# A change to a kernel

A Trainium2 kernel in Tile. Each change is traced through the code before it is run; then its result is given, and at the end why.

## The inputs

From the reference program:

~~~python
D_MODEL = 1024
BATCH = 1
SEQ = 1024
DEPTH = 1
CHUNK = 64
BAND_CHUNKS = 9
ATTN_HEADS = 8
HEAD_DIM = 64
ATTN_WIDTH = ATTN_HEADS * HEAD_DIM
POOL_WINDOWS = (2, 4, 8, 16)
POOL_GROUPS = len(POOL_WINDOWS)
POOL_WIDTH = D_MODEL // 2
POOL_GROUP_DIM = POOL_WIDTH // POOL_GROUPS
MAX_REL_DIST = 256
N_REL = 2 * MAX_REL_DIST + 1
D_FF = 2816
CONV_WIDTH = 3
N_BRANCH = 2
IN_WIDTH = 3 * ATTN_WIDTH + POOL_WIDTH + N_BRANCH * D_MODEL
EPS = 1e-6
kernel_name = "hybrid_chunk_attn_pool_sandwich"
_drawn_inputs = setup_inputs
def setup_inputs(seed: int = 0) -> dict:
    key = jax.random.key(seed)
    ks = jax.random.split(key, 20)
    f32 = jnp.float32
    def nrm(k, shape, s):
        return jax.random.normal(k, shape, f32) * s
    return {
        "x": jax.random.normal(ks[0], (BATCH, SEQ, D_MODEL), f32),
        "norm_mix_pre": 1.0 + nrm(ks[1], (DEPTH, D_MODEL), 0.05),
        "w_in": nrm(ks[2], (DEPTH, D_MODEL, IN_WIDTH), D_MODEL ** -0.5),
        "b_gate": nrm(ks[3], (DEPTH, N_BRANCH * D_MODEL), 0.01),
        "rel_bias": nrm(ks[4], (DEPTH, ATTN_HEADS, N_REL), 0.1),
        "w_attn_out": nrm(ks[5], (DEPTH, ATTN_WIDTH, D_MODEL), ATTN_WIDTH ** -0.5),
        "w_pool_group": nrm(ks[6], (DEPTH, POOL_GROUPS, POOL_GROUP_DIM, POOL_GROUP_DIM), POOL_GROUP_DIM ** -0.5),
        "pool_scale": 1.0 + nrm(ks[7], (DEPTH, POOL_WIDTH), 0.1),
        "w_pool_out": nrm(ks[8], (DEPTH, POOL_WIDTH, D_MODEL), POOL_WIDTH ** -0.5),
        "w_o": nrm(ks[9], (DEPTH, D_MODEL, D_MODEL), D_MODEL ** -0.5),
        "norm_mix_post": 1.0 + nrm(ks[10], (DEPTH, D_MODEL), 0.05),
        "norm_ffn_pre": 1.0 + nrm(ks[11], (DEPTH, D_MODEL), 0.05),
        "w_up": nrm(ks[12], (DEPTH, D_MODEL, 2 * D_FF), D_MODEL ** -0.5),
        "conv_w": nrm(ks[13], (DEPTH, CONV_WIDTH, 2 * D_FF), CONV_WIDTH ** -0.5),
        "conv_b": nrm(ks[14], (DEPTH, 2 * D_FF), 0.01),
        "w_down": nrm(ks[15], (DEPTH, D_FF, D_MODEL), D_FF ** -0.5),
        "norm_ffn_post": 1.0 + nrm(ks[16], (DEPTH, D_MODEL), 0.05),
    }
def setup_inputs(seed=0):
    import zlib
    import numpy as np
    out = dict(_drawn_inputs(seed))
    spreads = {}
    factors = {'b_gate': 8.0, 'rel_bias': 6.42, 'conv_b': 7.049}
    for name, (base, spread) in spreads.items():
        noise = np.random.default_rng([zlib.crc32(name.encode()), seed]).standard_normal(out[name].shape)
        drawn = base * np.exp(spread * noise) if base else spread * noise
        out[name] = __import__('jax').numpy.asarray(drawn.astype(out[name].dtype))
    for name, factor in factors.items():
        out[name] = (out[name] * factor).astype(out[name].dtype)
    return out
~~~

## The kernel

This version passes the check below.

~~~python
from contextlib import ExitStack
import numpy as np
import concourse.bass as bass
import concourse.tile as tile
from concourse import mybir
from concourse._compat import with_exitstack
from concourse.masks import make_identity
F32 = mybir.dt.float32
F32R = mybir.dt.float32r
AF = mybir.ActivationFunctionType
ALU = mybir.AluOpType
PSUM = bass.MemoryType.PSUM
DRAM = bass.MemoryType.DRAM
P = 128
S = 1024
D = 1024
H = 8
DH = 64
DFF = 2816
NG = DFF // P
POOL_WINDOWS = (2, 4, 8, 16)
EPS = 1e-6
C_GPRE = 0
C_BGATE = 8
C_PSCALE = 24
C_CB = 28
C_CW = 72
C_INV = 204
NCOL = 220
IN_PAIRS = (
    [(12, 13), (14, 15)]
    + [(0, 4), (1, 5), (2, 6), (3, 7)]
    + [(8, 9), (10, 11)]
    + [(16 + m, 24 + m) for m in range(8)]
)
@with_exitstack
def trunk(ctx, tc, xq, xn, w_in, cols, bias, w_ao, w_pg, w_po, w_o, gpost, w_up, w_dn, out):
    nc = tc.nc
    A, V, G = nc.scalar, nc.vector, nc.gpsimd
    const = ctx.enter_context(tc.tile_pool(name="const", bufs=1))
    rawp = ctx.enter_context(tc.tile_pool(name="rawp", bufs=5))
    wsp = ctx.enter_context(tc.tile_pool(name="wsp", bufs=5))
    dram = ctx.enter_context(tc.tile_pool(name="dram", bufs=1, space=DRAM))
    qk_d = dram.tile([4, 2, P, S], F32, name="qk_d")
    v_d = dram.tile([4, P, S], F32, name="v_d")
    sig_d = dram.tile([16, P, S], F32, name="sig_d")
    mx_d = dram.tile([4, P, S], F32, name="mx_d")
    tb_d = dram.tile([8, P, S], F32, name="tb_d")
    x1_d = dram.tile([8, P, D], F32, name="x1_d")
    g_d = dram.tile([NG, P, S], F32, name="g_d")
    cv = const.tile([P, NCOL], F32, name="cv")
    ident = const.tile([P, P], F32, name="ident")
    def raw_tile(name):
        return rawp.tile([P, 2048], F32, tag="raw", name=name)
    def split(hi, lo, src):
        A.copy(hi, src)
        V.tensor_tensor(lo, src, hi.bitcast(F32), ALU.subtract)
    def mm3(ps, wh, wl, xh, xl, start, stop):
        n = len(wh)
        for i in range(n):
            for p, (a, b) in enumerate(((wh, xh), (wh, xl), (wl, xh))):
                nc.tensor.matmul(
                    ps, a[i], b[i],
                    start=start and i == 0 and p == 0,
                    stop=stop and i == n - 1 and p == 2,
                    skip_group_check=True,
                )
    def split_w(src, name):
        wh = wsp.tile([P, 4, P], F32R, tag="wh", name=f"wh_{name}")
        wl = wsp.tile([P, 4, P], F32R, tag="wl", name=f"wl_{name}")
        split(wh, wl, src)
        return wh, wl
    def build_T(pool, q):
        T = {}
        def sp(name, src):
            hi = pool.tile([P, 4, 512], F32R, tag=f"{name}h", name=f"{name}h")
            lo = pool.tile([P, 4, 512], F32R, tag=f"{name}l", name=f"{name}l")
            for c in range(2):
                split(hi[:, 2 * c:2 * c + 2], lo[:, 2 * c:2 * c + 2], src[:, 2 * c:2 * c + 2])
            T[name] = (hi, lo)
        def sub(o, a, b, eng):
            for c in range(2):
                s = slice(2 * c, 2 * c + 2)
                eng.tensor_tensor(o[:, s], a[:, s], b[:, s], ALU.subtract)
        b11, b12, b21, b22 = q[0, 0], q[0, 1], q[1, 0], q[1, 1]
        sp("B11", b11)
        sub(b11, b12, b11, V)
        sp("T1", b11)
        sub(b12, b22, b12, V)
        sub(b11, b22, b11, V)
        sp("T2", b11)
        sp("B22", b22)
        sp("T3", b12)
        sp("B21", b21)
        sub(b21, b21, b11, V)
        sp("T4", b21)
        return T
    def strassen(raw, T, psp, tmp, name, evict):
        w = raw.rearrange("p (f q k c) -> p f q k c", f=2, q=2, k=4)
        w11, w12, w21, w22 = w[:, 0, 0], w[:, 0, 1], w[:, 1, 0], w[:, 1, 1]
        def st(n):
            return tmp.tile([P, 4, P], F32, tag="S", name=f"{n}_{name}", bufs=6)
        def pt(n):
            return tmp.tile([P, 512], F32, tag="pp", name=f"{n}_{name}", bufs=5)
        s1, s2, s3, s4 = st("s1"), st("s2"), st("s3"), st("s4")
        G.tensor_tensor(s1, w21, w22, ALU.add)
        G.tensor_tensor(s2, s1, w11, ALU.subtract)
        G.tensor_tensor(s4, w12, s2, ALU.subtract)
        G.tensor_tensor(s3, w11, w21, ALU.subtract)
        X = psp.tile([P, 512], F32, tag="X", name=f"X_{name}")
        Y = psp.tile([P, 512], F32, tag="Y", name=f"Y_{name}")
        Z = psp.tile([P, 512], F32, tag="Z", name=f"Z_{name}")
        def prod(ps, wsrc, tn, start, n):
            wh, wl = split_w(wsrc, f"{n}_{name}")
            th, tl = T[tn]
            mm3(ps, [wh[:, i] for i in range(4)], [wl[:, i] for i in range(4)],
                [th[:, i] for i in range(4)], [tl[:, i] for i in range(4)], start, True)
        p1, p5, u2 = pt("p1"), pt("p5"), pt("u2")
        prod(X, w11, "B11", True, "1")
        A.copy(p1, X)
        prod(Y, s1, "T1", True, "5")
        A.copy(p5, Y)
        prod(X, s2, "T2", False, "6")
        A.copy(u2, X)
        prod(Y, s4, "B22", False, "3")
        evict(0, 1, Y, u2)
        prod(X, s3, "T3", False, "7")
        evict(1, 1, X, p5)
        prod(Z, w12, "B21", True, "2")
        evict(0, 0, Z, p1)
        prod(X, w22, "T4", False, "4")
        evict(1, 0, X, None)
    def rstd_of(r, ssq, tmp, n):
        v = tmp.tile([P, n], F32, tag="rs_v", name="rs_v")
        s = tmp.tile([P, n], F32, tag="rs_s", name="rs_s")
        a = tmp.tile([P, n], F32, tag="rs_a", name="rs_a")
        V.tensor_scalar(v, ssq, 1.0 / D, EPS, ALU.mult, ALU.add)
        A.activation(s, v, AF.Sqrt)
        V.reciprocal(r, s)
        V.tensor_tensor(a, r, r, ALU.mult)
        V.tensor_tensor(a, a, v, ALU.mult)
        V.tensor_scalar(a, a, -0.5, 1.5, ALU.mult, ALU.add)
        V.tensor_tensor(r, r, a, ALU.mult)
    with ExitStack() as ph:
        Tp = ph.enter_context(tc.tile_pool(name="Tp1", bufs=1))
        tmp = ph.enter_context(tc.tile_pool(name="tmp1", bufs=2))
        psp = ph.enter_context(tc.tile_pool(name="ps1", bufs=2, space=PSUM))
        q = {}
        for ij in ((0, 0), (0, 1), (1, 1), (1, 0)):
            t = raw_tile("xq")
            q[ij] = t.rearrange("p (k n) -> p k n", k=4)
            nc.sync.dma_start(t, xq[ij[0], ij[1]])
            if ij == (0, 0):
                nc.sync.dma_start(cv, cols)
                w0 = raw_tile("win")
                nc.sync.dma_start(w0, w_in[0])
        make_identity(nc, ident)
        ones = const.tile([P, 1], F32, name="ones")
        G.memset(ones, 1.0)
        acc = [tmp.tile([P, 512], F32, tag="pp", bufs=5, name=f"acc{j}") for j in range(2)]
        for (i, j), t in q.items():
            for k in range(4):
                if (i, j) in ((0, 0), (0, 1)) and k == 0:
                    A.activation(acc[j], t[:, k], AF.Square)
                else:
                    sq = tmp.tile([P, 512], F32, tag="pp", bufs=5, name="sq")
                    A.activation(sq, t[:, k], AF.Square)
                    G.tensor_tensor(acc[j], acc[j], sq, ALU.add)
                c = C_GPRE + 4 * i + k
                V.tensor_scalar(t[:, k], t[:, k], cv[:, c:c + 1], None, ALU.mult)
        T = build_T(Tp, q)
        ssq = psp.tile([P, 512], F32, tag="m", name="ssq")
        for b in range(8):
            nc.tensor.matmul(ssq[:, b:b + 1], acc[b // 4][:, (b % 4) * P:(b % 4 + 1) * P], ones,
                             start=True, stop=True)
        r8 = tmp.tile([P, 8], F32, tag="r8", name="r8")
        rstd_of(r8, ssq[:, 0:8], tmp, 8)
        rstd_b = tmp.tile([P, S], F32, tag="rstd_b", name="rstd_b", bufs=1)
        for j in range(2):
            rb = tmp.tile([P, 4, P], F32, tag="pp", bufs=5, name="rb")
            V.tensor_copy(rb, r8[:, 4 * j:4 * j + 4].unsqueeze(2).to_broadcast([P, 4, P]))
            rps = psp.tile([P, 512], F32, tag="m", name="rps")
            for b in range(4):
                nc.tensor.matmul(rps[:, b * P:(b + 1) * P], rb[:, b], ident, start=True, stop=True)
            A.copy(rstd_b[:, 512 * j:512 * j + 512], rps)
        def pooled_path(u, m):
            w = POOL_WINDOWS[m]
            E = 16 + S
            src = u
            step = 1
            lo = 0
            while step < w:
                dst = tmp.tile([P, E], F32, tag="o", bufs=5, name=f"pl{m}_{step}")
                lo += step
                G.tensor_tensor(dst[:, lo:], src[:, lo:], src[:, lo - step:E - step], ALU.add)
                src = dst
                step *= 2
            pd = tmp.tile([P, S], F32, tag="o", name=f"pd{m}", bufs=5)
            V.scalar_tensor_tensor(pd, src[:, 16:], 1.0 / w, u[:, 16:], ALU.mult, ALU.subtract)
            e = w - 1
            V.tensor_tensor(pd[:, :e], src[:, 16:16 + e], cv[:, C_INV:C_INV + e], ALU.mult)
            V.tensor_tensor(pd[:, :e], pd[:, :e], u[:, 16:16 + e], ALU.subtract)
            wg = tmp.tile([P, P], F32, tag="S", bufs=6, name=f"wg{m}")
            nc.sync.dma_start(wg, w_pg[m])
            wgh = wsp.tile([P, P], F32R, tag="wh", name=f"wgh{m}")
            wgl = wsp.tile([P, P], F32R, tag="wl", name=f"wgl{m}")
            split(wgh, wgl, wg)
            mo = tmp.tile([P, S], F32, tag="o", name=f"mo{m}", bufs=5)
            for j in range(2):
                ph_, pl_ = split_w(pd[:, 512 * j:512 * j + 512].rearrange("p (a b) -> p a b", a=4), "pd")
                ph_, pl_ = ph_.rearrange("p a b -> p (a b)"), pl_.rearrange("p a b -> p (a b)")
                ps = psp.tile([P, 512], F32, tag="m", name=f"mxp{m}")
                mm3(ps, [wgh], [wgl], [ph_], [pl_], True, True)
                A.activation(mo[:, 512 * j:512 * j + 512], ps, AF.Identity,
                             scale=cv[:, C_PSCALE + m:C_PSCALE + m + 1])
            nc.sync.dma_start(mx_d[m], mo)
        for pi, (f0, f1) in enumerate(IN_PAIRS):
            if pi == 0:
                raw = w0
            else:
                raw = raw_tile("win")
                nc.sync.dma_start(raw, w_in[pi])
            isu = f0 in (12, 14)
            if isu:
                ot = []
                for f in range(2):
                    u = tmp.tile([P, 16 + S], F32, tag="o", bufs=5, name=f"u{f0 + f}")
                    G.memset(u[:, :16], 0.0)
                    ot.append(u)
                dst = [u[:, 16:] for u in ot]
            else:
                ot = [tmp.tile([P, S], F32, tag="o", name=f"o{pi}_{f}", bufs=5) for f in range(2)]
                dst = ot
            def evict(f, t, ps, add, dst=dst, fb=(f0, f1)):
                ts_ = slice(512 * t, 512 * t + 512)
                d = dst[f][:, ts_]
                src = ps
                if add is not None:
                    V.tensor_tensor(d, ps, add, ALU.add)
                    src = d
                if fb[f] < 4:
                    V.scalar_tensor_tensor(d, src, DH ** -0.5, rstd_b[:, ts_], ALU.mult, ALU.mult)
                else:
                    V.tensor_tensor(d, src, rstd_b[:, ts_], ALU.mult)
                if fb[f] >= 16:
                    c = C_BGATE + fb[f] - 16
                    A.activation(d, d, AF.Sigmoid, bias=cv[:, c:c + 1])
            strassen(raw, T, psp, tmp, f"i{pi}", evict)
            for f, fb in enumerate((f0, f1)):
                if isu:
                    pooled_path(ot[f], fb - 12)
                elif fb < 8:
                    nc.sync.dma_start(qk_d[fb % 4, fb // 4], ot[f])
                elif fb < 12:
                    nc.sync.dma_start(v_d[fb - 8], ot[f])
                else:
                    nc.sync.dma_start(sig_d[fb - 16], ot[f])
    atp = ExitStack()
    ap_ = atp.enter_context(tc.tile_pool(name="atp", bufs=1, side="right"))
    ath = ap_.tile([P, 4, S], F32R, name="ath")
    atl = ap_.tile([P, 4, S], F32R, name="atl")
    sgp = atp.enter_context(tc.tile_pool(name="sgp", bufs=2, side="right"))
    def out_block(wsrc, m, xh, xl, ps_tile, name, wp):
        wr = wp.tile([P, 4, P], F32, tag="wr", name=f"wr_{name}{m}")
        nc.sync.dma_start(wr, wsrc[m])
        wh, wl = split_w(wr, f"{name}{m}")
        r = []
        for j in range(2):
            ps = ps_tile()
            s = slice(512 * j, 512 * j + 512)
            mm3(ps, [wh[:, i] for i in range(4)], [wl[:, i] for i in range(4)],
                [xh[:, i, s] for i in range(4)], [xl[:, i, s] for i in range(4)], True, True)
            r.append((s, ps))
        return r
    with ExitStack() as ph:
        atn = ph.enter_context(tc.tile_pool(name="attn", bufs=2, side="right"))
        psS = ph.enter_context(tc.tile_pool(name="psS", bufs=2, space=PSUM))
        psT = ph.enter_context(tc.tile_pool(name="psT", bufs=1, space=PSUM))
        psf = ph.enter_context(tc.tile_pool(name="psf", bufs=2, space=PSUM))
        mxh = atn.tile([P, 4, S], F32R, name="mxh", bufs=1)
        mxl = atn.tile([P, 4, S], F32R, name="mxl", bufs=1)
        PT = []
        for i in range(2):
            pth = atn.tile([P, 6, 256], F32R, name=f"pth{i}", bufs=1)
            ptl = atn.tile([P, 6, 256], F32R, name=f"ptl{i}", bufs=1)
            for t in (pth, ptl):
                G.memset(t[:, 0, 128:256].bitcast(F32), 0.0)
                G.memset(t[:, 5, 0:128].bitcast(F32), 0.0)
            PT.append((pth, ptl))
        def f_tile():
            return psf.tile([P, 512], F32, tag="f", name="f")
        def head_pair(m):
            vt = sgp.tile([P, S], F32, tag="sg", name=f"vt{m}")
            nc.sync.dma_start(vt, v_d[m])
            vv = atn.tile([P, 8, 2, 2, DH], F32R, tag="vv", name=f"vv{m}")
            for b in range(2):
                ps = f_tile()
                for i in range(4):
                    k = 4 * b + i
                    nc.tensor.transpose(ps[:, i * P:(i + 1) * P], vt[:, k * P:(k + 1) * P], ident)
                pv = ps.rearrange("p (k h d) -> p k h d", k=4, h=2)
                hi = vv[:, 4 * b:4 * b + 4, :, 0, :]
                A.copy(hi, pv)
                V.tensor_tensor(vv[:, 4 * b:4 * b + 4, :, 1, :], pv, hi.bitcast(F32), ALU.subtract)
            return vv
        def head(h, vv):
            m, e = h // 2, h % 2
            raw = raw_tile(f"qk{h}").rearrange("p (a n) -> p a n", a=2)
            for i in range(2):
                nc.sync.dma_start(raw[64 * i:64 * i + 64],
                                  qk_d[m, :, e * 64:e * 64 + 64, :].rearrange("a p n -> p a n"))
            qs = atn.tile([P, S], F32R, tag="qs", name=f"qs{h}")
            kh = atn.tile([P, S], F32R, tag="kh", name=f"kh{h}")
            kl = atn.tile([P, S], F32R, tag="kl", name=f"kl{h}")
            A.copy(kh, raw[:, 1])
            A.copy(qs, raw[:, 0])
            V.tensor_tensor(kl, raw[:, 1], kh.bitcast(F32), ALU.subtract)
            V.tensor_tensor(qs[64:128], raw[64:128, 0], qs[64:128].bitcast(F32), ALU.subtract)
            bt = atn.tile([P, 640], F32, tag="bt", name=f"bt{h}")
            nc.sync.dma_start(bt, bias[h])
            G.memset(bt[0:64, 576:640], -1e30)
            G.memset(bt[64:128, 0:64], -1e30)
            for J in range(4):
                pth, ptl = PT[J % 2]
                for a in range(2):
                    j = 2 * J + a
                    n = min(P * (j + 1), 640)
                    k0 = max(0, P * j - 512)
                    pst = psS.tile([P, 1024], F32, tag="s", name="pst")
                    if n == 640:
                        for c in range(2):
                            for x, kk in enumerate((kh, kl)):
                                nc.tensor.matmul(
                                    pst[:, 512 * c:512 * c + 320], qs[:, j * P:(j + 1) * P],
                                    kk[:, k0 + 320 * c:k0 + 320 * c + 320],
                                    start=x == 0, stop=x == 1)
                        sv = pst.rearrange("p (c n) -> p c n", c=2)[:, :, :320]
                        bv = bt.rearrange("p (c n) -> p c n", c=2)
                    else:
                        nn = max(n, 256)
                        for x, kk in enumerate((kh, kl)):
                            nc.tensor.matmul(pst[:, :nn], qs[:, j * P:(j + 1) * P], kk[:, :nn],
                                             start=x == 0, stop=x == 1)
                        sv = pst[:, :n]
                        bv = bt[:, 640 - n:]
                    sm = atn.tile([P, 640], F32, tag="sm", name="sm")
                    so = sm.rearrange("p (c n) -> p c n", c=2) if n == 640 else sm[:, :n]
                    st = atn.tile([P, 4], F32, tag="st", name="st", bufs=4)
                    V.tensor_tensor_reduce(so, sv, bv, -1.0, 3e38, ALU.add, ALU.min, st[:, 0:1])
                    pe = atn.tile([P, 640], F32, tag="pe", name="pe", bufs=3)
                    A.activation(pe[:, :n], sm[:, :n], AF.Exp, scale=-1.0, bias=st[:, 0:1],
                                 accum_out=st[:, 1:2])
                    V.reciprocal(st[:, 2:3], st[:, 1:2])
                    V.tensor_scalar(pe[:, :n], pe[:, :n], st[:, 2:3], None, ALU.mult)
                    tp = psT.tile([P, 1024], F32, tag="t", name="tp")
                    nb = n // P
                    for b in range(nb):
                        nc.tensor.transpose(tp[:, b * P:(b + 1) * P], pe[:, b * P:(b + 1) * P], ident)
                    s0 = 4 + a - (nb - 1)
                    tv = tp[:, :n].rearrange("p (b q) -> p b q", b=nb)
                    hi = pth[:, s0:s0 + nb, a * P:(a + 1) * P]
                    A.copy(hi, tv)
                    V.tensor_tensor(ptl[:, s0:s0 + nb, a * P:(a + 1) * P], tv, hi.bitcast(F32),
                                    ALU.subtract)
                slots = [s for s in range(6) if 2 * J - 4 + s >= 0]
                f = f_tile()
                for s in slots:
                    kb = 2 * J - 4 + s
                    for x, t in enumerate((pth, ptl)):
                        nc.tensor.matmul(f[:, :256], vv[:, kb, e].rearrange("p a d -> p (a d)"),
                                         t[:, s], start=s == slots[0] and x == 0,
                                         stop=s == slots[-1] and x == 1)
                r = slice(64 * e, 64 * e + 64)
                o = slice(64 - 64 * e, 128 - 64 * e)
                sm2 = atn.tile([P, 256], F32, tag="sm2", name="sm2")
                A.copy(sm2[r], f[o, :256])
                V.tensor_tensor(sm2[r], f[r, :256], sm2[r], ALU.add)
                qsl = slice(256 * J, 256 * J + 256)
                A.copy(ath[r, m, qsl], sm2[r])
                V.tensor_tensor(atl[r, m, qsl], sm2[r], ath[r, m, qsl].bitcast(F32), ALU.subtract)
        def yb_block(m):
            sg = sgp.tile([P, S], F32, tag="sg", name=f"sgb{m}")
            nc.sync.dma_start(sg, sig_d[8 + m])
            for s, ps in out_block(w_po, m, mxh, mxl, f_tile, "yb", sgp):
                V.tensor_tensor(sg[:, s], ps, sg[:, s], ALU.mult)
            nc.sync.dma_start(tb_d[m], sg)
        for h in range(H):
            if h % 2 == 0:
                vv = head_pair(h // 2)
            head(h, vv)
            if h == 0:
                for m in range(4):
                    mr = sgp.tile([P, S], F32, tag="sg", name=f"mr{m}")
                    nc.sync.dma_start(mr, mx_d[m])
                    split(mxh[:, m], mxl[:, m], mr)
            yb_block(h)
    mixp = ExitStack()
    mp = mixp.enter_context(tc.tile_pool(name="mixp", bufs=1))
    mixh = mp.tile([P, 8, S], F32R, name="mixh")
    mixl = mp.tile([P, 8, S], F32R, name="mixl")
    wopa = mixp.enter_context(tc.tile_pool(name="wopa", bufs=4))
    with ExitStack() as ph:
        psy = ph.enter_context(tc.tile_pool(name="psy", bufs=4, space=PSUM))
        yp = ph.enter_context(tc.tile_pool(name="yp", bufs=2, side="right"))
        for m in range(8):
            sg = yp.tile([P, S], F32, tag="sga", name=f"sga{m}")
            nc.sync.dma_start(sg, sig_d[m])
            tb = yp.tile([P, S], F32, tag="tb", name=f"tb{m}")
            nc.sync.dma_start(tb, tb_d[m])
            for s, ps in out_block(w_ao, m, ath, atl,
                                   lambda: psy.tile([P, 512], F32, tag="y", name="y"), "ya", sgp):
                V.tensor_tensor(sg[:, s], ps, sg[:, s], ALU.mult)
                V.tensor_tensor(tb[:, s], sg[:, s], tb[:, s], ALU.add)
                split(mixh[:, m, s], mixl[:, m, s], tb[:, s])
    atp.close()
    wopb = mixp.enter_context(tc.tile_pool(name="wopb", bufs=4))
    wo = []
    for k2 in range(4):
        raw = raw_tile(f"wo{k2}")
        nc.sync.dma_start(raw.rearrange("p (k n) -> p k n", k=2),
                          w_o[2 * k2:2 * k2 + 2].rearrange("k p n -> p k n"))
        for k in range(2):
            wop = wopa if k2 < 2 else wopb
            hi = wop.tile([P, D], F32R, tag="woh", name=f"woh{2 * k2 + k}")
            lo = wop.tile([P, D], F32R, tag="wol", name=f"wol{2 * k2 + k}")
            split(hi, lo, raw[:, k * D:(k + 1) * D])
            wo.append((hi, lo))
    q = {(i, j): raw_tile(f"h2_{i}{j}").rearrange("p (k n) -> p k n", k=4)
         for i, j in ((0, 0), (1, 0), (0, 1), (1, 1))}
    with ExitStack() as ph:
        tmp = ph.enter_context(tc.tile_pool(name="tmp4", bufs=2, side="right"))
        psw = ph.enter_context(tc.tile_pool(name="psw", bufs=3, space=PSUM))
        pst4 = ph.enter_context(tc.tile_pool(name="pst4", bufs=1, space=PSUM))
        gp = tmp.tile([P, D], F32, name="gp", bufs=1)
        gf = tmp.tile([P, D], F32, name="gf", bufs=1)
        nc.sync.dma_start(gp, gpost[0:1].to_broadcast([P, D]))
        nc.sync.dma_start(gf, gpost[1:2].to_broadcast([P, D]))
        for t in range(8):
            xt = tmp.tile([P, D], F32, tag="xt", name=f"xt{t}")
            nc.sync.dma_start(xt, xn[t])
            ps = psw.tile([P, D], F32, tag="wo", name=f"wops{t}")
            sl = slice(t * P, t * P + P)
            for k in range(8):
                for x, (a, b) in enumerate(((mixh, 0), (mixh, 1), (mixl, 0))):
                    for c in range(2):
                        nc.tensor.matmul(ps[:, 512 * c:512 * c + 512], a[:, k, sl],
                                         wo[k][b][:, 512 * c:512 * c + 512],
                                         start=k == 0 and x == 0, stop=k == 7 and x == 2)
            st = tmp.tile([P, 4], F32, tag="st4", name=f"st{t}")
            x1 = tmp.tile([P, D], F32, tag="x1", name=f"x1_{t}")
            A.activation(x1, ps, AF.Square, accum_out=st[:, 0:1])
            rstd_of(st[:, 1:2], st[:, 0:1], tmp, 1)
            V.scalar_tensor_tensor(x1, ps, st[:, 1:2], gp, ALU.mult, ALU.mult)
            V.tensor_tensor(x1, x1, xt, ALU.add)
            nc.sync.dma_start(x1_d[t], x1)
            A.activation(xt, x1, AF.Square, accum_out=st[:, 2:3])
            rstd_of(st[:, 3:4], st[:, 2:3], tmp, 1)
            V.scalar_tensor_tensor(xt, x1, st[:, 3:4], gf, ALU.mult, ALU.mult)
            tp = pst4.tile([P, D], F32, tag="tp4", name=f"tp{t}")
            for b in range(8):
                nc.tensor.transpose(tp[:, b * P:(b + 1) * P], xt[:, b * P:(b + 1) * P], ident)
            js = slice((t % 4) * P, (t % 4) * P + P)
            for i in range(2):
                A.copy(q[i, t // 4][:, :, js],
                       tp[:, 512 * i:512 * i + 512].rearrange("p (k n) -> p k n", k=4))
    mixp.close()
    with ExitStack() as ph:
        Tp = ph.enter_context(tc.tile_pool(name="Tp5", bufs=1))
        tmp = ph.enter_context(tc.tile_pool(name="tmp5", bufs=2))
        psp = ph.enter_context(tc.tile_pool(name="ps5", bufs=2, space=PSUM))
        T = build_T(Tp, q)
        for g in range(NG):
            raw = raw_tile(f"wup{g}")
            nc.sync.dma_start(raw, w_up[g])
            hu = []
            for f in range(2):
                u = tmp.tile([P, 2 + S], F32, tag="hu", name=f"hu{g}_{f}", bufs=3)
                G.memset(u[:, :2], 0.0)
                hu.append(u)
            def evict(f, t, ps, add, hu=hu):
                d = hu[f][:, 2 + 512 * t:514 + 512 * t]
                if add is None:
                    A.copy(d, ps)
                else:
                    V.tensor_tensor(d, ps, add, ALU.add)
            strassen(raw, T, psp, tmp, f"u{g}", evict)
            hc = []
            for f in range(2):
                b = g + NG * f
                c = tmp.tile([P, S], F32, tag="hc", name=f"hc{g}_{f}", bufs=3)
                A.activation(c, hu[f][:, 2:], AF.Identity, scale=cv[:, C_CW + 88 + b:C_CW + 89 + b],
                             bias=cv[:, C_CB + b:C_CB + b + 1])
                for i in range(2):
                    V.scalar_tensor_tensor(c, hu[f][:, i:i + S], cv[:, C_CW + 44 * i + b:C_CW + 44 * i + b + 1],
                                           c, ALU.mult, ALU.add)
                hc.append(c)
            A.activation(hc[1], hc[1], AF.Gelu_apprx_tanh)
            V.tensor_tensor(hc[0], hc[0], hc[1], ALU.mult)
            nc.sync.dma_start(g_d[g], hc[0])
    with ExitStack() as ph:
        gpl = ph.enter_context(tc.tile_pool(name="gpl", bufs=24))
        wdp = ph.enter_context(tc.tile_pool(name="wdp", bufs=4))
        tmp = ph.enter_context(tc.tile_pool(name="tmp6", bufs=2))
        psd = ph.enter_context(tc.tile_pool(name="psd", bufs=4, space=PSUM))
        gp = tmp.tile([P, D], F32, name="gp6", bufs=1)
        nc.sync.dma_start(gp, gpost[2:3].to_broadcast([P, D]))
        CH = 2
        for hh in range(2):
            pss = [psd.tile([P, D], F32, tag="dn", name=f"dn{hh}_{t}") for t in range(4)]
            for k2 in range(NG // CH):
                raw = raw_tile(f"wd{hh}_{k2}")
                nc.sync.dma_start(raw.rearrange("p (k n) -> p k n", k=2),
                                  w_dn[2 * k2:2 * k2 + 2].rearrange("k p n -> p k n"))
                wd, gg = [], []
                for k in range(2):
                    kt = 2 * k2 + k
                    hi = wdp.tile([P, D], F32R, tag="wdh", name=f"wdh{hh}_{kt}")
                    lo = wdp.tile([P, D], F32R, tag="wdl", name=f"wdl{hh}_{kt}")
                    split(hi, lo, raw[:, k * D:(k + 1) * D])
                    wd.append((hi, lo))
                    gr = tmp.tile([P, 512], F32, tag="gr", name=f"gr{hh}_{kt}", bufs=3)
                    nc.sync.dma_start(gr, g_d[kt][:, 512 * hh:512 * hh + 512])
                    gh = gpl.tile([P, 512], F32R, tag="gh", name=f"gh{hh}_{kt}")
                    gl = gpl.tile([P, 512], F32R, tag="gl", name=f"gl{hh}_{kt}")
                    split(gh, gl, gr)
                    gg.append((gh, gl))
                for t in range(4):
                    sl = slice(t * P, t * P + P)
                    for k in range(2):
                        kt = 2 * k2 + k
                        for x, (a, b) in enumerate(((0, 0), (0, 1), (1, 0))):
                            for c in range(2):
                                nc.tensor.matmul(
                                    pss[t][:, 512 * c:512 * c + 512], gg[k][a][:, sl],
                                    wd[k][b][:, 512 * c:512 * c + 512],
                                    start=kt == 0 and x == 0, stop=kt == NG - 1 and x == 2)
            for t in range(4):
                tt = 4 * hh + t
                ps = pss[t]
                x1 = tmp.tile([P, D], F32, tag="x16", name=f"x16_{tt}")
                nc.sync.dma_start(x1, x1_d[tt])
                st = tmp.tile([P, 4], F32, tag="st6", name=f"st6_{tt}")
                o = tmp.tile([P, D], F32, tag="o6", name=f"o6_{tt}")
                A.activation(o, ps, AF.Square, accum_out=st[:, 0:1])
                rstd_of(st[:, 1:2], st[:, 0:1], tmp, 1)
                V.scalar_tensor_tensor(o, ps, st[:, 1:2], gp, ALU.mult, ALU.mult)
                V.tensor_tensor(o, o, x1, ALU.add)
                nc.sync.dma_start(out[tt], o)
def _layout(inp):
    a = {k: np.asarray(v) for k, v in inp.items()}
    x = a["x"][0]
    r = {}
    r["xq"] = x.T.reshape(2, 4, P, 2, 512).transpose(0, 3, 2, 1, 4).reshape(2, 2, P, 2048)
    r["xn"] = x.reshape(8, P, D)
    def pairs(w, pr):
        nb = w.shape[1] // P
        w = w.reshape(2, 4, P, nb, P)
        w = w[:, :, :, np.array(pr)]
        return w.transpose(3, 2, 4, 0, 1, 5).reshape(len(pr), P, 2048)
    r["w_in"] = pairs(a["w_in"][0], IN_PAIRS)
    inv = np.broadcast_to((1.0 / np.arange(1, 17)).astype(np.float32)[:, None], (16, P))
    cw = a["conv_w"][0].reshape(3 * 44, P)
    r["cols"] = np.concatenate([
        a["norm_mix_pre"][0].reshape(8, P), a["b_gate"][0].reshape(16, P),
        a["pool_scale"][0].reshape(4, P), a["conv_b"][0].reshape(44, P), cw, inv], 0).T
    idx = np.clip(np.arange(P)[:, None] + 512 - np.arange(640)[None, :], -256, 256) + 256
    r["bias"] = a["rel_bias"][0][:, idx]
    def blocks(w):
        return w.reshape(4, P, 8, P).transpose(2, 1, 0, 3)
    r["w_ao"] = blocks(a["w_attn_out"][0])
    r["w_pg"] = a["w_pool_group"][0]
    r["w_po"] = blocks(a["w_pool_out"][0])
    r["w_o"] = a["w_o"][0].reshape(8, P, D)
    r["gpost"] = np.concatenate([a["norm_mix_post"], a["norm_ffn_pre"], a["norm_ffn_post"]], 0)
    r["w_up"] = pairs(a["w_up"][0], [(i, NG + i) for i in range(NG)])
    r["w_dn"] = a["w_down"][0].reshape(NG, P, D)
    return {k: np.ascontiguousarray(v) for k, v in r.items()}
def kernel(**inputs):
    import concourse.bacc as bacc
    from concourse.bass_utils import run_bass_kernel_spmd
    nc = bacc.Bacc("TRN2", target_bir_lowering=False, num_devices=1, dynamic_dma_scratch_size=1024)
    arrays, args = {}, []
    for name, a in _layout(inputs).items():
        arrays[f"in_{name}"] = a
        args.append(nc.dram_tensor(f"in_{name}", a.shape, mybir.dt.from_np(a.dtype),
                                   kind="ExternalInput").ap())
    args.append(nc.dram_tensor("out_0_dram", (8, P, D), F32, kind="ExternalOutput").ap())
    with tile.TileContext(nc) as tc:
        trunk(tc, *args)
    r = run_bass_kernel_spmd(nc, [arrays], core_ids=[0])
    return r.results[0]["out_0_dram"].reshape(1, S, D)
~~~

## The check

Each version is built for the chip and then run in the instruction-level simulator with its race detector on. The run must end, and the outputs must be finite and agree with the reference within bounds. A version can fail by a data race, a semaphore race, a deadlock, NaN or inf, wrong values, a read of memory that it has not written, or a refusal by the build. The simulator fills memory that was never written with NaN and refuses most reads of bytes that still belong to an earlier tile. Tile gives a tile its slot at its first write; tiles of one tag take their slots in the order in which the code first writes them, while other ready work may be reordered; a deadlock over slots is found when the kernel is built.

## Change 1, to the kernel above

~~~diff
--- before.py
+++ after.py
@@ -28,8 +28,8 @@
 C_INV = 204
 NCOL = 220
 IN_PAIRS = (
-    [(12, 13), (14, 15)]
-    + [(0, 4), (1, 5), (2, 6), (3, 7)]
+    [(0, 4), (1, 5), (2, 6), (3, 7)]
+    + [(12, 13), (14, 15)]
     + [(8, 9), (10, 11)]
     + [(16 + m, 24 + m) for m in range(8)]
 )
@@ -38,10 +38,11 @@
     nc = tc.nc
     A, V, G = nc.scalar, nc.vector, nc.gpsimd
     const = ctx.enter_context(tc.tile_pool(name="const", bufs=1))
-    rawp = ctx.enter_context(tc.tile_pool(name="rawp", bufs=5))
-    wsp = ctx.enter_context(tc.tile_pool(name="wsp", bufs=5))
+    rawp = ctx.enter_context(tc.tile_pool(name="rawp", bufs=6))
+    wsp = ctx.enter_context(tc.tile_pool(name="wsp", bufs=4))
     dram = ctx.enter_context(tc.tile_pool(name="dram", bufs=1, space=DRAM))
     qk_d = dram.tile([4, 2, P, S], F32, name="qk_d")
+    u_d = dram.tile([4, P, S], F32, name="u_d")
     v_d = dram.tile([4, P, S], F32, name="v_d")
     sig_d = dram.tile([16, P, S], F32, name="sig_d")
     mx_d = dram.tile([4, P, S], F32, name="mx_d")
@@ -52,9 +53,9 @@
     ident = const.tile([P, P], F32, name="ident")
     def raw_tile(name):
         return rawp.tile([P, 2048], F32, tag="raw", name=name)
-    def split(hi, lo, src):
+    def split(hi, lo, src, eng=None):
         A.copy(hi, src)
-        V.tensor_tensor(lo, src, hi.bitcast(F32), ALU.subtract)
+        (eng or V).tensor_tensor(lo, src, hi.bitcast(F32), ALU.subtract)
     def mm3(ps, wh, wl, xh, xl, start, stop):
         n = len(wh)
         for i in range(n):
@@ -65,10 +66,10 @@
                     stop=stop and i == n - 1 and p == 2,
                     skip_group_check=True,
                 )
-    def split_w(src, name):
+    def split_w(src, name, eng=None):
         wh = wsp.tile([P, 4, P], F32R, tag="wh", name=f"wh_{name}")
         wl = wsp.tile([P, 4, P], F32R, tag="wl", name=f"wl_{name}")
-        split(wh, wl, src)
+        split(wh, wl, src, eng)
         return wh, wl
     def build_T(pool, q):
         T = {}
@@ -99,7 +100,7 @@
         w = raw.rearrange("p (f q k c) -> p f q k c", f=2, q=2, k=4)
         w11, w12, w21, w22 = w[:, 0, 0], w[:, 0, 1], w[:, 1, 0], w[:, 1, 1]
         def st(n):
-            return tmp.tile([P, 4, P], F32, tag="S", name=f"{n}_{name}", bufs=6)
+            return tmp.tile([P, 4, P], F32, tag="S", name=f"{n}_{name}", bufs=5)
         def pt(n):
             return tmp.tile([P, 512], F32, tag="pp", name=f"{n}_{name}", bufs=5)
         s1, s2, s3, s4 = st("s1"), st("s2"), st("s3"), st("s4")
@@ -183,7 +184,10 @@
             for b in range(4):
                 nc.tensor.matmul(rps[:, b * P:(b + 1) * P], rb[:, b], ident, start=True, stop=True)
             A.copy(rstd_b[:, 512 * j:512 * j + 512], rps)
-        def pooled_path(u, m):
+        def pooled_path(m):
+            u = tmp.tile([P, 16 + S], F32, tag="o", name=f"u{m}", bufs=5)
+            G.memset(u[:, :16], 0.0)
+            nc.sync.dma_start(u[:, 16:], u_d[m])
             w = POOL_WINDOWS[m]
             E = 16 + S
             src = u
@@ -192,7 +196,7 @@
             while step < w:
                 dst = tmp.tile([P, E], F32, tag="o", bufs=5, name=f"pl{m}_{step}")
                 lo += step
-                G.tensor_tensor(dst[:, lo:], src[:, lo:], src[:, lo - step:E - step], ALU.add)
+                V.tensor_tensor(dst[:, lo:], src[:, lo:], src[:, lo - step:E - step], ALU.add)
                 src = dst
                 step *= 2
             pd = tmp.tile([P, S], F32, tag="o", name=f"pd{m}", bufs=5)
@@ -200,7 +204,7 @@
             e = w - 1
             V.tensor_tensor(pd[:, :e], src[:, 16:16 + e], cv[:, C_INV:C_INV + e], ALU.mult)
             V.tensor_tensor(pd[:, :e], pd[:, :e], u[:, 16:16 + e], ALU.subtract)
-            wg = tmp.tile([P, P], F32, tag="S", bufs=6, name=f"wg{m}")
+            wg = tmp.tile([P, P], F32, tag="S", bufs=5, name=f"wg{m}")
             nc.sync.dma_start(wg, w_pg[m])
             wgh = wsp.tile([P, P], F32R, tag="wh", name=f"wgh{m}")
             wgl = wsp.tile([P, P], F32R, tag="wl", name=f"wgl{m}")
@@ -220,17 +224,7 @@
             else:
                 raw = raw_tile("win")
                 nc.sync.dma_start(raw, w_in[pi])
-            isu = f0 in (12, 14)
-            if isu:
-                ot = []
-                for f in range(2):
-                    u = tmp.tile([P, 16 + S], F32, tag="o", bufs=5, name=f"u{f0 + f}")
-                    G.memset(u[:, :16], 0.0)
-                    ot.append(u)
-                dst = [u[:, 16:] for u in ot]
-            else:
-                ot = [tmp.tile([P, S], F32, tag="o", name=f"o{pi}_{f}", bufs=5) for f in range(2)]
-                dst = ot
+            dst = [tmp.tile([P, S], F32, tag="o", name=f"o{pi}_{f}", bufs=5) for f in range(2)]
             def evict(f, t, ps, add, dst=dst, fb=(f0, f1)):
                 ts_ = slice(512 * t, 512 * t + 512)
                 d = dst[f][:, ts_]
@@ -247,23 +241,25 @@
                     A.activation(d, d, AF.Sigmoid, bias=cv[:, c:c + 1])
             strassen(raw, T, psp, tmp, f"i{pi}", evict)
             for f, fb in enumerate((f0, f1)):
-                if isu:
-                    pooled_path(ot[f], fb - 12)
-                elif fb < 8:
-                    nc.sync.dma_start(qk_d[fb % 4, fb // 4], ot[f])
+                if fb < 8:
+                    nc.sync.dma_start(qk_d[fb % 4, fb // 4], dst[f])
                 elif fb < 12:
-                    nc.sync.dma_start(v_d[fb - 8], ot[f])
+                    nc.sync.dma_start(v_d[fb - 8], dst[f])
+                elif fb < 16:
+                    nc.sync.dma_start(u_d[fb - 12], dst[f])
                 else:
-                    nc.sync.dma_start(sig_d[fb - 16], ot[f])
+                    nc.sync.dma_start(sig_d[fb - 16], dst[f])
+            if 7 <= pi < 11:
+                pooled_path(pi - 7)
     atp = ExitStack()
     ap_ = atp.enter_context(tc.tile_pool(name="atp", bufs=1, side="right"))
     ath = ap_.tile([P, 4, S], F32R, name="ath")
     atl = ap_.tile([P, 4, S], F32R, name="atl")
     sgp = atp.enter_context(tc.tile_pool(name="sgp", bufs=2, side="right"))
-    def out_block(wsrc, m, xh, xl, ps_tile, name, wp):
+    def out_block(wsrc, m, xh, xl, ps_tile, name, wp, eng=None):
         wr = wp.tile([P, 4, P], F32, tag="wr", name=f"wr_{name}{m}")
         nc.sync.dma_start(wr, wsrc[m])
-        wh, wl = split_w(wr, f"{name}{m}")
+        wh, wl = split_w(wr, f"{name}{m}", eng)
         r = []
         for j in range(2):
             ps = ps_tile()
@@ -275,7 +271,7 @@
     with ExitStack() as ph:
         atn = ph.enter_context(tc.tile_pool(name="attn", bufs=2, side="right"))
         psS = ph.enter_context(tc.tile_pool(name="psS", bufs=2, space=PSUM))
-        psT = ph.enter_context(tc.tile_pool(name="psT", bufs=1, space=PSUM))
+        psT = ph.enter_context(tc.tile_pool(name="psT", bufs=2, space=PSUM))
         psf = ph.enter_context(tc.tile_pool(name="psf", bufs=2, space=PSUM))
         mxh = atn.tile([P, 4, S], F32R, name="mxh", bufs=1)
         mxl = atn.tile([P, 4, S], F32R, name="mxl", bufs=1)
@@ -292,7 +288,7 @@
         def head_pair(m):
             vt = sgp.tile([P, S], F32, tag="sg", name=f"vt{m}")
             nc.sync.dma_start(vt, v_d[m])
-            vv = atn.tile([P, 8, 2, 2, DH], F32R, tag="vv", name=f"vv{m}")
+            vv = rawp.tile([P, 8, 2, 2, DH], F32R, tag="raw", name=f"vv{m}")
             for b in range(2):
                 ps = f_tile()
                 for i in range(4):
@@ -315,13 +311,14 @@
             A.copy(kh, raw[:, 1])
             A.copy(qs, raw[:, 0])
             V.tensor_tensor(kl, raw[:, 1], kh.bitcast(F32), ALU.subtract)
-            V.tensor_tensor(qs[64:128], raw[64:128, 0], qs[64:128].bitcast(F32), ALU.subtract)
+            G.tensor_tensor(qs[64:128], raw[64:128, 0], qs[64:128].bitcast(F32), ALU.subtract)
             bt = atn.tile([P, 640], F32, tag="bt", name=f"bt{h}")
             nc.sync.dma_start(bt, bias[h])
             G.memset(bt[0:64, 576:640], -1e30)
             G.memset(bt[64:128, 0:64], -1e30)
             for J in range(4):
                 pth, ptl = PT[J % 2]
+                pes = []
                 for a in range(2):
                     j = 2 * J + a
                     n = min(P * (j + 1), 640)
@@ -343,45 +340,66 @@
                                              start=x == 0, stop=x == 1)
                         sv = pst[:, :n]
                         bv = bt[:, 640 - n:]
-                    sm = atn.tile([P, 640], F32, tag="sm", name="sm")
+                    sm = atn.tile([P, 640], F32, tag="sm", name="sm", bufs=3)
                     so = sm.rearrange("p (c n) -> p c n", c=2) if n == 640 else sm[:, :n]
                     st = atn.tile([P, 4], F32, tag="st", name="st", bufs=4)
                     V.tensor_tensor_reduce(so, sv, bv, -1.0, 3e38, ALU.add, ALU.min, st[:, 0:1])
-                    pe = atn.tile([P, 640], F32, tag="pe", name="pe", bufs=3)
+                    pe = atn.tile([P, 640], F32, tag="pe", name="pe", bufs=4)
                     A.activation(pe[:, :n], sm[:, :n], AF.Exp, scale=-1.0, bias=st[:, 0:1],
                                  accum_out=st[:, 1:2])
                     V.reciprocal(st[:, 2:3], st[:, 1:2])
-                    V.tensor_scalar(pe[:, :n], pe[:, :n], st[:, 2:3], None, ALU.mult)
-                    tp = psT.tile([P, 1024], F32, tag="t", name="tp")
-                    nb = n // P
-                    for b in range(nb):
-                        nc.tensor.transpose(tp[:, b * P:(b + 1) * P], pe[:, b * P:(b + 1) * P], ident)
-                    s0 = 4 + a - (nb - 1)
-                    tv = tp[:, :n].rearrange("p (b q) -> p b q", b=nb)
-                    hi = pth[:, s0:s0 + nb, a * P:(a + 1) * P]
-                    A.copy(hi, tv)
-                    V.tensor_tensor(ptl[:, s0:s0 + nb, a * P:(a + 1) * P], tv, hi.bitcast(F32),
-                                    ALU.subtract)
+                    G.tensor_scalar(pe[:, :n], pe[:, :n], st[:, 2:3], None, ALU.mult)
+                    pes.append((pe, n // P))
+                fl = [t.rearrange("p s q -> p (s q)") for t in (pth, ptl)]
+                (pa, na), (pb, nb) = pes
+                sa, sb = 5 - na, 6 - nb
+                if J == 0:
+                    banks = [[(pa, 0, 1, sa, 0), (pb, 0, 2, sb, 1)]]
+                elif J == 1:
+                    banks = [[(pa, 0, 3, sa, 0)], [(pb, 0, 4, sb, 1)]]
+                else:
+                    banks = [[(pa, 1, 4, 1, 0)], [(pa, 0, 1, 0, 0), (pb, 0, 1, 1, 1)], [(pb, 1, 4, 2, 1)]]
+                for runs in banks:
+                    tp = psT.tile([P, 512], F32, tag="t", name="tp")
+                    c = 0
+                    for pe, b0, n, s0, a in runs:
+                        for b in range(b0, b0 + n):
+                            nc.tensor.transpose(tp[:, c * P:(c + 1) * P], pe[:, b * P:(b + 1) * P], ident)
+                            c += 1
+                    if J >= 2 and len(runs) == 2:
+                        moves = [(0, 2, [t[:, 0:768].rearrange("p (b q) -> p b q", b=2)[:, :, :P] for t in fl])]
+                    else:
+                        moves, c = [], 0
+                        for pe, b0, n, s0, a in runs:
+                            moves.append((c, n, [t[:, s0:s0 + n, a * P:(a + 1) * P] for t in (pth, ptl)]))
+                            c += n
+                    for c, n, (hi, lo) in moves:
+                        tv = tp[:, c * P:(c + n) * P].rearrange("p (b q) -> p b q", b=n)
+                        A.copy(hi, tv)
+                        V.tensor_tensor(lo, tv, hi.bitcast(F32), ALU.subtract)
+                if J % 2 == 0:
+                    f = f_tile()
                 slots = [s for s in range(6) if 2 * J - 4 + s >= 0]
-                f = f_tile()
+                fo = f[:, 256 * (J % 2):256 * (J % 2) + 256]
                 for s in slots:
                     kb = 2 * J - 4 + s
                     for x, t in enumerate((pth, ptl)):
-                        nc.tensor.matmul(f[:, :256], vv[:, kb, e].rearrange("p a d -> p (a d)"),
+                        nc.tensor.matmul(fo, vv[:, kb, e].rearrange("p a d -> p (a d)"),
                                          t[:, s], start=s == slots[0] and x == 0,
                                          stop=s == slots[-1] and x == 1)
+                if J % 2 == 0:
+                    continue
                 r = slice(64 * e, 64 * e + 64)
                 o = slice(64 - 64 * e, 128 - 64 * e)
-                sm2 = atn.tile([P, 256], F32, tag="sm2", name="sm2")
-                A.copy(sm2[r], f[o, :256])
-                V.tensor_tensor(sm2[r], f[r, :256], sm2[r], ALU.add)
-                qsl = slice(256 * J, 256 * J + 256)
-                A.copy(ath[r, m, qsl], sm2[r])
-                V.tensor_tensor(atl[r, m, qsl], sm2[r], ath[r, m, qsl].bitcast(F32), ALU.subtract)
+                sm2 = atn.tile([P, 512], F32, tag="sm2", name="sm2")
+                A.copy(sm2[r], f[o])
+                V.tensor_tensor(sm2[r], f[r], sm2[r], ALU.add)
+                qsl = slice(256 * J - 256, 256 * J + 256)
+                split(ath[r, m, qsl], atl[r, m, qsl], sm2[r], G)
         def yb_block(m):
             sg = sgp.tile([P, S], F32, tag="sg", name=f"sgb{m}")
             nc.sync.dma_start(sg, sig_d[8 + m])
-            for s, ps in out_block(w_po, m, mxh, mxl, f_tile, "yb", sgp):
+            for s, ps in out_block(w_po, m, mxh, mxl, f_tile, "yb", sgp, G):
                 V.tensor_tensor(sg[:, s], ps, sg[:, s], ALU.mult)
             nc.sync.dma_start(tb_d[m], sg)
         for h in range(H):
@@ -392,7 +410,7 @@
                 for m in range(4):
                     mr = sgp.tile([P, S], F32, tag="sg", name=f"mr{m}")
                     nc.sync.dma_start(mr, mx_d[m])
-                    split(mxh[:, m], mxl[:, m], mr)
+                    split(mxh[:, m], mxl[:, m], mr, G)
             yb_block(h)
     mixp = ExitStack()
     mp = mixp.enter_context(tc.tile_pool(name="mixp", bufs=1))
~~~

### Trace

1. Hunks in order.
 - `IN_PAIRS`: qk pairs become pi 0–3, u pairs pi 4–5, v pairs 6–7, gates 8–15.
 - `rawp` 5→6, `wsp` 5→4, new DRAM tile `u_d`.
 - `split`, `split_w` and `out_block` take `eng`; tag `S` 6→5.
 - `pooled_path(m)` loads `u` from `u_d`, adds on V, and is called at pi 7–10. `dst` is always two [P,S] tiles of tag `o`.
 - `psT` becomes 2 × one bank; `vv` moves to tag `raw`; `qs` subtraction, `pe` scaling and some splits go to G; `sm` 3, `pe` 4.
 - Probability transposes are packed into one-bank groups; `f` holds two J values; `sm2` is 512 wide.

2. Does the pair order still match the weights? `_layout` calls `pairs(a["w_in"][0], IN_PAIRS)`, so `w_in[pi]` follows the same list. `w0` loads `w_in[0]`, now (0,4). Eviction keys on `fb`: q <4 is scaled, 12–15 take only `rstd_b`, ≥16 the sigmoid. Besides `w0` at pi=0, nothing is tied to a fixed pi except the new `7 <= pi < 11`.

3. Who writes `u_d` before it is read? pi=4 writes u_d[0], u_d[1]; pi=5 writes u_d[2], u_d[3]. pi=7 reads u_d[0], pi=10 reads u_d[3]. A same-queue issue order would not be enough, since two DMAs on one queue are not ordered in completion (the Trainium skill, "DMA: Bandwidth & Descriptors"). `u_d` is a pool tile, so the write-read dependency is tracked and waited on. `mx_d` is complete by pi=10, before the attention phase.

4. Is each pooled read covered? `u[:, :16]` is memset, `u[:, 16:]` comes from the DMA. For m=3: lo=1 reads u from 0; lo=3 reads pl1 from 1; lo=7 reads pl2 from 3; lo=15 reads pl4 from 7; `pd` reads from 16. Every read starts at or after its source's first written column.

5. Tag `o`, 5 slots, m=3: u, pl1, pl2, pl4, pl8, then pd. u is live until the second `pd[:, :e]` line; pl1, pl2 and pl4 are finished by pl8. Slots come from the free pool, so pd takes one released by an early pl tile. The live set at pd is u, pl8, pd. The two `dst` tiles of pi=10 leave once their DMAs end, and the next pair's `dst` is first written after `mo`. No cycle.

6. Tag `S` with 5: s1–s4 of one product set plus one more tile; each is released by its splits and sums. `wg` takes one at a time. Tags `wh` and `wl` with 4: the pooled path holds `wgh` and up to two `pd` halves. Enough.

7. Space in phase 1, bytes per partition. const: 880 padded to 896, 512, 32 = 1440. raw 6×8192 = 49152. wsp 8×2048 = 16384. Tp1 14×8192 = 114688. tmp1: pp 10240, S 10240, o 5×4160 = 20800, rstd_b 4096, small 256 = 45632. Sum 227296. The active size is 229376 (the Trainium skill, "SBUF — State Buffer"); taking `dynamic_dma_scratch_size=1024` as bytes per partition leaves about 228,200. Margin about 900. The smaller scratch is a setting of this kernel; with the usual 16 KiB even the passing 225248 would not fit.

8. Other phases. Shared base 1440+49152+16384 = 66976.
 - Attention: ath/atl 32768, sgp 12288, atn = 32768+24576+24576+5120+7680+128+10240+4096 = 109184; total 221216.
 - ya: 65536+32768+32768+12288+16384 added gives 226720.
 - Up projection: 114688, and tmp5 10240+10240+12384+12288 = 45152, giving 226816.
 - Down: 98304+32768+26880 added gives 224928.
 Phase 1 stays the maximum, and it fits. PSUM in attention: 4+2+2 = 8 banks.

9. `vv` in tag `raw`: 8·2·2·64·4 = 8192 bytes, exactly a raw slot. It lives for two heads, beside the qk raws, each released after four reads. Six slots do not lock. Later the four `h2` tiles are first written after the four `wo` raws, which their splits release; then two slots remain for `wup`.

10. Do transposed blocks reach the right slots? The required first slot is 5+a−count.
 - J=0: na=1, nb=2, sa=4, sb=4. One group of 3 blocks; slots 4,5 are read. Slot 5 at a=0 is the memset zero.
 - J=1: na=3, nb=4, sa=2, sb=2; groups of 3 and 4 blocks. Slots 2–5 are read, all covered.
 - J=2 and 3: pa blocks 1–4 go to slots 1–4, a=0. pa block 0 goes to slot 0 a=0, pb block 0 to slot 1 a=1, pb blocks 1–4 to slots 2–5 a=1. Slot 0 a=1 and slot 5 a=0 keep the zeros.
 The paired move views flat columns 0:768 as 2×384 and takes 128 of each: 0:128 is slot 0 a=0, 384:512 is slot 1 a=1 (256+128). Correct.

11. Are loop names clobbered? The runs loops rebind `pe`, `n`, `a`, `s0`, `c`, after `for a in range(2)` has ended. `e`, `m`, `vv`, `pth`, `ptl` and `f` are untouched. `tp` is read only over `c*P:(c+n)*P`, each written by its transposes: 3 blocks at J=0, at most 4 otherwise, within 512 columns. A.copy and V both read that bank; same-bank accesses by two engines are serialized.

12. Does the second half of `f` destroy the first? At J=1 `start` on `f[:, 256:512]` clears the bank's bits, not its data (the Trainium skill, "PSUM — Partial Sum Buffer"). It would only hurt if J=0's group were still open. J=0's `stop` matmul is traced earlier, and two TensorE instructions on one bank keep queue order, so the group is closed. No J=0 add follows. The same happens with J=2 and 3 on a new tile.

13. `f` slots: J even allocates, J odd evicts, and no other `f_tile()` is called in between; `head_pair` and `yb_block` lie outside the J loop. Eviction: `sm2[r]` takes `f[o]`, then `f[r]` is added; 512 columns. `qsl` is 0:512 at J=1 and 512:1024 at J=3, covering `ath` and `atl`.

14. Are the G operands legal? `raw`, `qs`, `pe`, `st`, `wr`, `mr`, `sm2`, `ath`, `atl` are all SBUF; none is PSUM. The two inputs on `qs[64:128]` and on `sm2[r]` start at equal partitions. The transposed-block subtraction reading `tp` stays on V. F32R as a G output is the one form new here; its element size and values are those of V's subtraction. `G.tensor_scalar` reads `st[:, 2:3]` after V's reciprocal under a tracked dependency.

15. Weighing. No fault was met. The narrowest build point is phase 1 at 227296 of about 228,200 bytes. The riskiest new access is the shared `f` bank, closed by J=0's `stop=s == slots[-1] and x == 1` coming before J=1's first `start`. The forecast is that the version will pass.

Verdict before the run: it passes the check (chance of passing: 86 in 100).

### Result

The version passed the check.

## Why change 1 passed

A near version deadlocked:

~~~text
DeadlockException: Deadlock detected!
Tile pd0_1102 (needed by I-1103, InstTensorScalarPtr from kernel.py::199) is waiting for a slot of tag 'o' of pool 'tmp1' (bufs=5); all of that tag's slots are held by pl0_1_1100, u12_818, u13_820, u14_960, u15_962.
Tile wg2_1316 (needed by I-1317, InstDMACopy from kernel.py::204) is waiting for a slot of tag 'S' of pool 'tmp1' (bufs=5); all of that tag's slots are held by s1_i6_1170, s2_i6_1171, s3_i6_1172, s4_i6_1173, wg1_1140.
Tile win_2108 (needed by I-2109, InstDMACopy from kernel.py::223) is waiting for a slot of tag 'raw' of pool 'rawp' (bufs=6); all of that tag's slots are held by win_1166, win_1382, win_1524, win_1670, win_1816, win_1962.
[cut]
~~~

From that version to this one:

~~~diff
--- before.py
+++ after.py
@@ -43,4 +43,5 @@
     dram = ctx.enter_context(tc.tile_pool(name="dram", bufs=1, space=DRAM))
     qk_d = dram.tile([4, 2, P, S], F32, name="qk_d")
+    u_d = dram.tile([4, P, S], F32, name="u_d")
     v_d = dram.tile([4, P, S], F32, name="v_d")
     sig_d = dram.tile([16, P, S], F32, name="sig_d")
@@ -184,5 +185,8 @@
                 nc.tensor.matmul(rps[:, b * P:(b + 1) * P], rb[:, b], ident, start=True, stop=True)
             A.copy(rstd_b[:, 512 * j:512 * j + 512], rps)
-        def pooled_path(u, m):
+        def pooled_path(m):
+            u = tmp.tile([P, 16 + S], F32, tag="o", name=f"u{m}", bufs=5)
+            G.memset(u[:, :16], 0.0)
+            nc.sync.dma_start(u[:, 16:], u_d[m])
             w = POOL_WINDOWS[m]
             E = 16 + S
@@ -215,5 +219,4 @@
                              scale=cv[:, C_PSCALE + m:C_PSCALE + m + 1])
             nc.sync.dma_start(mx_d[m], mo)
-        later = []
         for pi, (f0, f1) in enumerate(IN_PAIRS):
             if pi == 0:
@@ -222,15 +225,5 @@
                 raw = raw_tile("win")
                 nc.sync.dma_start(raw, w_in[pi])
-            isu = f0 in (12, 14)
-            if isu:
-                ot = []
-                for f in range(2):
-                    u = tmp.tile([P, 16 + S], F32, tag="o", bufs=5, name=f"u{f0 + f}")
-                    G.memset(u[:, :16], 0.0)
-                    ot.append(u)
-                dst = [u[:, 16:] for u in ot]
-            else:
-                ot = [tmp.tile([P, S], F32, tag="o", name=f"o{pi}_{f}", bufs=5) for f in range(2)]
-                dst = ot
+            dst = [tmp.tile([P, S], F32, tag="o", name=f"o{pi}_{f}", bufs=5) for f in range(2)]
             def evict(f, t, ps, add, dst=dst, fb=(f0, f1)):
                 ts_ = slice(512 * t, 512 * t + 512)
@@ -248,16 +241,15 @@
                     A.activation(d, d, AF.Sigmoid, bias=cv[:, c:c + 1])
             strassen(raw, T, psp, tmp, f"i{pi}", evict)
-            for a in later:
-                pooled_path(*a)
-            later = []
             for f, fb in enumerate((f0, f1)):
-                if isu:
-                    later.append((ot[f], fb - 12))
-                elif fb < 8:
-                    nc.sync.dma_start(qk_d[fb % 4, fb // 4], ot[f])
+                if fb < 8:
+                    nc.sync.dma_start(qk_d[fb % 4, fb // 4], dst[f])
                 elif fb < 12:
-                    nc.sync.dma_start(v_d[fb - 8], ot[f])
+                    nc.sync.dma_start(v_d[fb - 8], dst[f])
+                elif fb < 16:
+                    nc.sync.dma_start(u_d[fb - 12], dst[f])
                 else:
-                    nc.sync.dma_start(sig_d[fb - 16], ot[f])
+                    nc.sync.dma_start(sig_d[fb - 16], dst[f])
+            if 7 <= pi < 11:
+                pooled_path(pi - 7)
     atp = ExitStack()
     ap_ = atp.enter_context(tc.tile_pool(name="atp", bufs=1, side="right"))
~~~

The weak spot is tag `o` in `tmp1`, with 5 slots. The near version queued `later.append((ot[f], fb - 12))` and ran the queue only after the next pair's `strassen`. When the first pooled path began, u12, u13, u14 and u15 held four slots and `pl0_1` took the fifth. `pd0` found none. u12 and `pl0_1` are both read in writing `pd0`, and the other three u tiles wait for later pooled paths, so nothing could be released. The message lists exactly these five holders. The waits on tags `S` and `raw` are likely consequences.

Here a u block leaves through `nc.sync.dma_start(u_d[fb - 12], dst[f])`, so its slot waits only on that DMA. Each path reloads one block with `nc.sync.dma_start(u[:, 16:], u_d[m])`. At `pd` it needs three tiles: u, the last sum and `pd`. `mo` comes after u has had its last read. The pi 7 to 10 `dst` pair depends on its own output DMAs alone. `u_d[0]` to `u_d[3]` are written at pi 4 and 5 and first read at pi 7, an order that Tile's dependency tracking keeps. The slot rule comes from the message and the check's text.

The trace in hindsight. The forecast was right. Step 5 decided it: at `pd` the live set is u, the last sum and `pd`, three of five slots, and the `dst` tiles leave through DMAs. Step 3 supplies the other half, the write of `u_d` before its read. One remark in step 14 is too narrow: F32R as a G output is not the only new form, since `G.tensor_scalar` with the per-partition scalar `st[:, 2:3]` is also new on G in this kernel. The recount gives 227296 bytes for phase 1, 221216 for attention, 226720, 226816 and 224928 for the later phases that step 8 lists, and 8 PSUM banks in attention. Step 8 leaves out the `w_o` phase, which comes to 222880 bytes and does not change the maximum. Step 7 took the scratch as bytes per partition; the pass shows that the space suffices but does not isolate that reading. It settles in the checker that G accepts an F32R output and that the shared `f` bank keeps its first half; how either behaves on a chip is not run.

To carry over. When work on tiles of a small tag is deferred across loop trips, count the deferred inputs together with every tile that the consumer needs before it can release one. Where they are spilled to DRAM instead, check that each block is written before its reload and recount the live set.
